# A change to a kernel

A Trainium2 kernel in Tile. Each change is traced through the code before it is run; then its result is given, and at the end why.

## The inputs

From the reference program:

~~~python
D_MODEL = 1024
BATCH = 1
SEQ = 512
DEPTH = 2
HEAD_DIM = 64
SWA_Q_HEADS = 8
SWA_KV_HEADS = 2
WINDOW = 128
BLOCK = 128
DIFF_HEADS = 4
DIFF_QK_DIM = 64
DIFF_V_DIM = 2 * DIFF_QK_DIM
D_FF = ((8 * D_MODEL // 3 + 127) // 128) * 128
CONV_WIDTH = 3
ROPE_THETA = 10000.0
EPS = 1e-6
NEG = -1e30
SWA_Q = SWA_Q_HEADS * HEAD_DIM
SWA_KV = SWA_KV_HEADS * HEAD_DIM
DIFF_Q = DIFF_HEADS * 2 * DIFF_QK_DIM
DIFF_V = DIFF_HEADS * DIFF_V_DIM
IN_COLS = SWA_Q + 2 * SWA_KV + 2 * DIFF_Q + DIFF_V
MIX_WIDTH = SWA_Q + DIFF_V
kernel_name = "hybrid_swa_sink_diffattn_convglu"
_drawn_inputs = setup_inputs
def setup_inputs(seed: int = 0) -> dict:
    key = jax.random.key(seed)
    ks = jax.random.split(key, 20)
    f32 = jnp.float32
    nrm = lambda k, shp, sc: jax.random.normal(k, shp, f32) * sc
    L = DEPTH
    return {
        "x": nrm(ks[0], (BATCH, SEQ, D_MODEL), 1.0),
        "g_attn": 1.0 + nrm(ks[1], (L, D_MODEL), 0.02),
        "w_in": nrm(ks[2], (L, D_MODEL, IN_COLS), D_MODEL ** -0.5),
        "qn_a": 1.0 + nrm(ks[3], (L, HEAD_DIM), 0.02),
        "kn_a": 1.0 + nrm(ks[4], (L, HEAD_DIM), 0.02),
        "sink": nrm(ks[5], (L, SWA_Q_HEADS), 0.5),
        "qn_b": 1.0 + nrm(ks[6], (L, DIFF_QK_DIM), 0.02),
        "kn_b": 1.0 + nrm(ks[7], (L, DIFF_QK_DIM), 0.02),
        "lq1": nrm(ks[8], (L, DIFF_QK_DIM), 0.1),
        "lk1": nrm(ks[9], (L, DIFF_QK_DIM), 0.1),
        "lq2": nrm(ks[10], (L, DIFF_QK_DIM), 0.1),
        "lk2": nrm(ks[11], (L, DIFF_QK_DIM), 0.1),
        "subln": 1.0 + nrm(ks[12], (L, DIFF_V_DIM), 0.02),
        "w_out": nrm(ks[13], (L, MIX_WIDTH, D_MODEL), MIX_WIDTH ** -0.5),
        "g_ffn": 1.0 + nrm(ks[14], (L, D_MODEL), 0.02),
        "w_up": nrm(ks[15], (L, D_MODEL, 2 * D_FF), D_MODEL ** -0.5),
        "conv_w": nrm(ks[16], (L, CONV_WIDTH, D_FF), CONV_WIDTH ** -0.5),
        "conv_b": nrm(ks[17], (L, D_FF), 0.02),
        "w_down": nrm(ks[18], (L, D_FF, D_MODEL), D_FF ** -0.5),
    }
def setup_inputs(seed=0):
    import zlib
    import numpy as np
    out = dict(_drawn_inputs(seed))
    spreads = {}
    factors = {'qn_a': 8.0,
     'kn_a': 8.0,
     'sink': 8.0,
     'qn_b': 4.513,
     'kn_b': 4.176,
     'lq1': 4.022,
     'lk2': 3.483,
     'subln': 4.042,
     'g_ffn': 3.007,
     'conv_b': 4.45}
    for name, (base, spread) in spreads.items():
        noise = np.random.default_rng([zlib.crc32(name.encode()), seed]).standard_normal(out[name].shape)
        drawn = base * np.exp(spread * noise) if base else spread * noise
        out[name] = __import__('jax').numpy.asarray(drawn.astype(out[name].dtype))
    for name, factor in factors.items():
        out[name] = (out[name] * factor).astype(out[name].dtype)
    return out
~~~

## The kernel

This version passes the check below. Parts that the changes do not touch are left out, as marked.

~~~python
import math
from contextlib import ExitStack
import numpy as np
import concourse.bass as bass
import concourse.tile as tile
from concourse import mybir
from concourse._compat import with_exitstack
F32 = mybir.dt.float32
F32R = mybir.dt.float32r
AF = mybir.ActivationFunctionType
ALU = mybir.AluOpType
AX = mybir.AxisListType.X
P = 128
S = 512
D = 1024
NK = D // P
NT = S // P
DEPTH = 2
HD = 64
D_FF = 2816
NF = D_FF // P
# ... lines 22 to 32 stand in the diff
FIRST_MM = 1
N_COL = NK + NK + 3 * NF + NF + 1
N_ROW = 4 * HD + 8 + 4 * HD
@with_exitstack
def kernel_body(
    ctx: ExitStack,
    tc: tile.TileContext,
    xT: bass.AP,
    w_in: bass.AP,
    w_out0: bass.AP,
    w_out1: bass.AP,
    w_up: bass.AP,
    w_down: tuple,
    col_par: bass.AP,
    row_par: bass.AP,
# ... lines 48 to 52 left out
):
# ... lines 54 to 56 left out
    sb = ctx.enter_context(tc.tile_pool(name="sb", bufs=1))
    ps = ctx.enter_context(tc.tile_pool(name="ps", bufs=1, space=PSUM))
    def pair(name):
        return sb.tile([P, 2, S], F32R, tag="pair", bufs=8, name=name)
    def keep(name):
        return sb.tile([P, 2, S], F32R, tag="keep", bufs=10, name=name)
    def hid(name, part):
        return sb.tile([P, S], F32R, tag=f"hid{part}", bufs=NK, name=name)
    def prob(name):
        return sb.tile([P, 2, S], F32R, tag="prob", bufs=4, name=name)
    def tmp(name, n=S):
        return sb.tile([P, S + 16], F32, tag="tmp", bufs=8, name=name)[:, :n]
    def rp(name):
        return sb.tile([P, 2, CW], F32, tag="rp", bufs=RP, name=name)
    def small(name, n):
        return sb.tile([P, n], F32, tag="small", bufs=28, name=name)
    def smp(name, n):
        return sb.tile([P, n], F32, tag="smp", bufs=SMP, name=name)
    def mm(name):
        return ps.tile([P, S], F32, tag="mm", bufs=2, name=name)
    def at(name):
        return ps.tile([P, S], F32, tag="at", bufs=2, name=name)
    def sc2(name):
        return ps.tile([P, 2, S], F32, tag="sc", bufs=1, name=name)
    def accum(name):
        return ps.tile([P, S], F32, tag="acc", bufs=1, name=name)
    def tq(name):
        return ps.tile([P, S], F32, tag="tq", bufs=1, name=name)
    cyc = {"i": 0}
    def wide(name):
        cyc["i"] += 1
        i = cyc["i"] % 5
        return sc2(name)[:, 0] if i == 4 else (mm, at)[i % 2](name)
    def turn(name):
        cyc["i"] += 1
        return (mm, at)[cyc["i"] % 2](name)
    def run(gen):
        for _ in gen:
            pass
# ... lines 96 to 113 stand in the diff
    ident = const.tile([P, P], F32, name="ident")
    cols = const.tile([P, DEPTH, N_COL + 7], F32, name="cols")
    rope_sb = const.tile([P, 2, NT, HD], F32, name="rope_sb")
    mask_sb = const.tile([P, 3 * P], F32, name="mask_sb")
    unit = const.tile([P, 16], F32, name="unit")
    ones, nhalf, warm, gate, zero = (unit[:, i:i + 1] for i in range(5))
    nc.gpsimd.memset(ones, 1.0)
    nc.gpsimd.memset(nhalf, -0.5)
    nc.gpsimd.memset(zero, 0.0)
    c0 = NK
    c1 = c0 + NK
# ... lines 125 to 127 left out
    for l in range(depth):
        for c in range(len(CHUNKS)):
            for u in range(2):
                units.append((w_in[l, c, u], (4, CW), "in" if c < EARLY_IN else "inb"))
        for d in range(4):
            units.append((w_out0[l, d], (8, P), "out"))
        for p in range(2):
            for d in range(2):
                units.append((w_out1[l, p, d], (8, P), "out"))
        for pi, (f0, f1) in enumerate(FF_PARTS):
            for f in range(f0, f1):
                for j in range(2):
                    units.append((w_up[l, f, j], (NK, P), "up"))
            for d in range(NK):
                for u in range(2):
                    units.append((w_down[pi][l, d, u], ((f1 - f0) // 2, P), "down"))
    state = {"emitted": 0, "used": 0}
    ready = []
    def emit_unit():
        i = state["emitted"]
        src, (k, n), kind = units[i]
        raw = sb.tile([P, k, n], F32, tag="wr", bufs=2, name=f"wr{i}")
        hi = sb.tile([P, k, n], F32R, tag="wh", bufs=3, name=f"wh{i}")
        lo = sb.tile([P, k, n], F32R, tag="wl", bufs=3, name=f"wl{i}")
        nc.sync.dma_start(raw, src)
        eng = nc.gpsimd if kind in ("inb", "out") else nc.vector
# ... lines 154 to 158 left out
        eng.tensor_tensor(out=lo, in0=raw, in1=hi, op=ALU.subtract)
# ... lines 160 to 166 left out
        nc.tensor.matmul(acc, lhsT=a[0], rhs=b[0], start=start, stop=False)
        nc.tensor.matmul(acc, lhsT=a[0], rhs=b[1], start=False, stop=False)
        nc.tensor.matmul(acc, lhsT=a[1], rhs=b[0], start=False, stop=stop)
    class Norm:
# ... lines 171 to 176 left out
            self.part = sb.tile([P, S], F32, tag="tab", bufs=3, name=f"{name}_sum")
        def add(self, k, x):
# ... lines 179 to 185 left out
        def square(self, k):
            sq = self.part if k == 0 else tmp(f"{self.name}_q{k}")
            nc.scalar.activation(sq, self.x[k], AF.Square, **({"scale": gate} if self.first else {}))
            if k:
                eng = nc.vector if self.first else nc.gpsimd
                eng.tensor_tensor(out=self.part, in0=self.part, in1=sq, op=ALU.add)
        def rms(self):
            acc = accum(f"{self.name}_ss")
            for t in range(NT):
                nc.tensor.matmul(acc[:, t:t + 1], lhsT=self.part[:, t * P:(t + 1) * P], rhs=ones,
                                 start=True, stop=True)
            v = small(f"{self.name}_v", NT)
            nc.vector.tensor_scalar(out=v, in0=acc[:, 0:NT], scalar1=1.0 / D, scalar2=EPS,
                                    op0=ALU.mult, op1=ALU.add)
            r = small(f"{self.name}_r", NT)
            rsqrt(r, v)
            return r
    def rsqrt(o, i):
        e = nhalf if len(i.shape) == 2 else nhalf.unsqueeze(2)
        nc.gpsimd.tensor_tensor(out=o, in0=i, in1=e.broadcast_to(list(i.shape)), op=ALU.pow)
    def split_out(hi, lo, src):
        split(nc.vector, hi, lo, src)
    nc.scalar.activation(warm, ones, AF.Copy, scale=ones)
# ... lines 209 to 217 left out
    norm = Norm(0, 0, "na0")
    first_banks = []
    for tp in range(2):
# ... lines 221 to 223 left out
    for k in range(NK):
        norm.add(k, x_sb[k])
        raw, hi, lo = (v[:, k % 4] for v in first_w[k // 4])
# ... lines 227 to 235 left out
    for k in range(NK):
        norm.square(k)
    for l in range(depth):
# ... lines 239 to 241 left out
        tabs = [None] * 4
        def make_tabs(which):
            for i in which:
                tabs[i] = sb.tile([P, 2, NT, HD], F32, tag="tab", bufs=3, name=f"tab{l}_{i}")
                g = rows[:, i * HD:(i + 1) * HD]
                nc.gpsimd.tensor_tensor(out=tabs[i][:, 0], in0=rope_sb[:, 0],
                                  in1=g.unsqueeze(1).broadcast_to([P, NT, HD]), op=ALU.mult)
                for h in range(2):
                    gs = rows[:, i * HD + 32 * (1 - h):i * HD + 32 * (1 - h) + 32]
                    nc.gpsimd.tensor_tensor(out=tabs[i][:, 1, :, 32 * h:32 * h + 32],
                                      in0=rope_sb[:, 1, :, 32 * h:32 * h + 32],
                                      in1=gs.unsqueeze(1).broadcast_to([P, NT, 32]), op=ALU.mult)
        make_tabs((1, 0))
        if l:
            make_tabs((2, 3))
        sink = rows[:, 256:264]
        nsink = sb.tile([P, 8], F32, tag="nsink", bufs=2, name=f"nsink{l}")
        nc.vector.tensor_scalar(out=nsink, in0=sink, scalar1=-1.0, scalar2=None, op0=ALU.mult)
        lv = rows[:, 264:264 + 256].rearrange("p (a b d) -> p a b d", a=2, b=2)
        lprod = tmp(f"lprod{l}")[:, :2 * HD]
        lp = lprod.rearrange("p (a d) -> p a d", a=2)
        nc.vector.tensor_tensor(out=lp, in0=lv[:, :, 0], in1=lv[:, :, 1], op=ALU.mult)
        ldot = small(f"ldot{l}", 2)
        nc.vector.tensor_reduce(out=ldot, in_=lp, axis=AX, op=ALU.add)
        lexp = small(f"lexp{l}", 2)
        nc.scalar.activation(lexp, ldot, AF.Exp)
# ... lines 268 to 276 stand in the diff
                bank = alloc(f"pj{l}_{name}_{tp}").rearrange("p (t c) -> p t c", t=2)
                bank = [bank[:, i] for i in range(2)]
                for i in range(2):
                    t = 2 * tp + i
                    for k in range(NK):
# ... lines 282 to 302 stand in the diff
            sv = smp(f"sv_{nm}", 2 * nh).rearrange("p (t h) -> p t h", t=2)
            if rq is None:
                nc.vector.tensor_scalar(out=sv, in0=ss, scalar1=1.0 / HD, scalar2=EPS, op0=ALU.mult, op1=ALU.add)
                rs = smp(f"rs_{nm}", 2 * nh).rearrange("p (t h) -> p t h", t=2)
# ... lines 307 to 336 stand in the diff
        va = (va_t[:, 0], va_t[:, 1])
# ... lines 338 to 367 stand in the diff
        for i in range(4):
            y_hi[i], y_lo[i] = ya[i // 2][0][:, i % 2], ya[i // 2][1][:, i % 2]
        def a_scores(ip, qb):
            kb0, kb1 = max(qb - 1, 0), min(qb + 2, NT)
            n = (kb1 - kb0) * P
# ... lines 373 to 381 stand in the diff
                    for g in range(2):
                        rs = slice(g * HD, (g + 1) * HD)
                        nc.tensor.matmul(sc[g][:, :n], lhsT=q[u][rs, i, qb * P:(qb + 1) * P],
                                         rhs=k[v][rs, kb0 * P:kb1 * P], start=j == 0, stop=j == 2)
                for g in range(2):
                    s = tmp(f"so_{nm}_{i}_{g}")
                    nc.vector.tensor_tensor_reduce(out=s[:, :n], in0=sc[g][:, :n], in1=mask_sb[:, m0:m0 + n],
# ... lines 389 to 395 stand in the diff
            ngm = small(f"ng_{nm}", 4)
            nc.vector.tensor_tensor(out=pairs(mx), in0=pairs(mx), in1=rq, op=ALU.mult)
            nc.vector.scalar_tensor_tensor(out=pairs(ngm), in0=pairs(mx), scalar=-1.0, in1=by_g(nsink),
# ... lines 399 to 445 stand in the diff
            v = keep(f"vb{l}_{half}_{tp}")
            vb[half, tp] = (v[:, 0], v[:, 1])
            for i in range(2):
                o = slice(i * CW, (i + 1) * CW)
                v_out(bank[i], v[:, 0, o], v[:, 1, o], 2 * tp + i)
        b_st = {}
# ... lines 452 to 501 stand in the diff
            for b in range(NT):
# ... lines 503 to 590 stand in the diff
                acc = alloc(f"wo{l}_{p}_{d}")
                for k in range(nk):
# ... lines 593 to 602 stand in the diff
                wh, wl = w[d // 4]
                for i, (a, y) in enumerate(((wh, y_hi), (wl, y_hi), (wh, y_lo))):
# ... lines 605 to 623 stand in the diff
        r_tok2 = norm.rms()
        rps = accum(f"rps{l}")
        for t in range(NT):
            nc.tensor.matmul(rps[:, t * P:(t + 1) * P], lhsT=r_tok2[:, t:t + 1].broadcast_to([P, P]), rhs=ident,
                             start=True, stop=True)
        rb = tmp(f"rb{l}")
        nc.scalar.copy(rb, rps)
        h = norm
        if l + 1 < depth:
            norm = Norm(l + 1, 0, f"na{l + 1}")
        for pi, (f0, f1) in enumerate(FF_PARTS):
            act = []
            for f in range(f0, f1):
                acc = []
                for j in range(2):
                    w = next_unit()
                    a = wide(f"up{l}_{f}_{j}")
                    for k in range(NK):
                        mm3(a, (w[0][:, k, :], w[1][:, k, :]), (h.hi[k], h.lo[k]), k == 0, k == NK - 1)
                    acc.append(a)
                g = tmp(f"gp{l}_{f}", S + 2)
                nc.gpsimd.memset(g[:, 0:1], 0.0)
                nc.gpsimd.memset(g[:, S + 1:S + 2], 0.0)
                nc.vector.tensor_tensor(out=g[:, 1:S + 1], in0=acc[0], in1=rb, op=ALU.mult)
                cv = tmp(f"cv{l}_{f}")
                cw = [cols[:, l, c1 + j * NF + f:c1 + j * NF + f + 1] for j in range(3)]
                nc.scalar.activation(cv, g[:, 1:S + 1], AF.Identity, scale=cw[1], bias=cols[:, l, c2 + f:c2 + f + 1])
                nc.vector.scalar_tensor_tensor(out=cv, in0=g[:, 0:S], scalar=cw[0], in1=cv, op0=ALU.mult, op1=ALU.add)
                nc.vector.scalar_tensor_tensor(out=cv, in0=g[:, 2:S + 2], scalar=cw[2], in1=cv, op0=ALU.mult, op1=ALU.add)
                nc.scalar.activation(cv, cv, AF.Silu)
                nc.gpsimd.tensor_tensor(out=cv, in0=cv, in1=rb, op=ALU.mult)
                nc.vector.tensor_tensor(out=cv, in0=cv, in1=acc[1], op=ALU.mult)
                a = (pair if f % 2 else keep)(f"act{l}_{f}")
                split_out(a[:, 0], a[:, 1], cv)
                act.append((a[:, 0], a[:, 1]))
            last = pi == len(FF_PARTS) - 1
            for d in range(NK):
                acc = wide(f"dn{l}_{pi}_{d}")
                nk = f1 - f0
                for k in range(nk):
# ... lines 664 to 666 left out
                    mm3(acc, (w[0][:, kk, :], w[1][:, kk, :]), act[k], k == 0, k == nk - 1)
                nc.vector.tensor_tensor(out=x_sb[d], in0=x_sb[d], in1=acc, op=ALU.add)
                if last:
                    if l + 1 < depth:
                        norm.add(d, x_sb[d])
                        if d > 1:
                            norm.square(d - 2)
                        if d == NK - 1:
                            norm.square(d - 1)
                            norm.square(d)
                    else:
                        nc.sync.dma_start(out_v[:, d], x_sb[d])
def _lay_out(inp):
    a = {k: np.asarray(v) for k, v in inp.items()}
    L = DEPTH
    o = {}
    o["xT"] = np.ascontiguousarray(a["x"][0].T)
    heads = [np.arange(h * HD, (h + 1) * HD) for h in range(8)]
    perm_a = np.concatenate([np.concatenate([heads[i], heads[4 + i]]) for i in range(4)])
# ... lines 686 to 693 stand in the diff
    w = a["w_out"][:, rows, :].reshape(L, 8, P, NK, P)
    o["w_out0"] = np.ascontiguousarray(
        w[:, :4].reshape(L, 4, P, 4, 2, P).transpose(0, 3, 2, 4, 1, 5).reshape(L, 4, P, 8, P))
    o["w_out1"] = np.ascontiguousarray(
        w[:, 4:].reshape(L, 2, 2, P, 2, 4, P).transpose(0, 1, 4, 3, 5, 2, 6).reshape(L, 2, 2, P, 8, P))
    w = a["w_up"].reshape(L, NK, P, 2, NF, P)
    o["w_up"] = np.ascontiguousarray(w.transpose(0, 4, 3, 2, 1, 5))
    w = a["w_down"].reshape(L, NF, P, NK, P)
    for i, (f0, f1) in enumerate(FF_PARTS):
        o[f"w_down{i}"] = np.ascontiguousarray(
            w[:, f0:f1].reshape(L, 2, (f1 - f0) // 2, P, NK, P).transpose(0, 4, 1, 3, 2, 5))
    col = lambda v: v.reshape(L, -1, P).transpose(2, 0, 1)
    o["col_par"] = np.ascontiguousarray(np.concatenate(
        [col(a["g_attn"]), col(a["g_ffn"]), col(a["conv_w"].reshape(L, -1)), col(a["conv_b"]), col(a["subln"])], axis=2))
    o["row_par"] = np.ascontiguousarray(np.concatenate(
        [a[n] for n in ("qn_a", "kn_a", "qn_b", "kn_b", "sink", "lq1", "lk1", "lq2", "lk2")], axis=1))
    return o
def _shape_constants():
    inv = np.float32(1.0) / (np.float32(10000.0) ** (np.arange(0, HD, 2, dtype=np.float32) / np.float32(HD)))
    ang = np.arange(S, dtype=np.float32)[:, None] * inv[None, :].astype(np.float32)
    c, s = np.cos(ang), np.sin(ang)
    tab = np.stack([np.concatenate([c, c], 1), np.concatenate([-s, s], 1)]).astype(np.float32)
    tab = np.ascontiguousarray(tab.reshape(2, NT, P, HD).transpose(2, 0, 1, 3))
    q = np.arange(P)[:, None]
    k = np.arange(P)[None, :]
    m = np.zeros((P, 3, P), np.float32)
    m[:, 0][k < q] = NEG
    m[:, 2][k > q] = NEG
    return {"rope": tab, "mask": m.reshape(P, 3 * P), "ident": np.eye(P, dtype=np.float32)}
def _build(nc, arrays, depth=DEPTH):
    ap = {n: nc.dram_tensor(n, v.shape, F32, kind="ExternalInput").ap() for n, v in arrays.items()}
    out = nc.dram_tensor("outT", (D, S), F32, kind="ExternalOutput").ap()
# ... lines 726 to 738 left out
~~~

## The check

Each version is built for the chip and then run in the instruction-level simulator with its race detector on. The run must end, and the outputs must be finite and agree with the reference within bounds. A version can fail by a data race, a semaphore race, a deadlock, NaN or inf, wrong values, a read of memory that it has not written, or a refusal by the build. The simulator fills memory that was never written with NaN and refuses most reads of bytes that still belong to an earlier tile. Tile gives a tile its slot at its first write; tiles of one tag take their slots in the order in which the code first writes them, while other ready work may be reordered; a deadlock over slots is found when the kernel is built.

## Change 1, to the kernel above

~~~diff
--- before.py
+++ after.py
@@ -22,11 +22,9 @@
 EPS = 1e-6
 NEG = -1e30
 FF_PARTS = ((0, 12), (12, 22))
-CHUNKS = ("akv", "aq0", "aq1", "bv0", "bq0", "bk0", "bv1", "bq1", "bk1")
+CHUNKS = ("akv", "aq0", "aq1", "bq0", "bk0", "bv0", "bq1", "bk1", "bv1")
 CW = 256
-ATT = 92.0
 AHEAD = 3
-LAG = 2
 RP = 4
 SMP = 12
 EARLY_IN = 4
@@ -96,18 +94,35 @@
     def chain(*gens):
         for g in gens:
             yield from g
-    def weave(*tracks):
-        live = [[g, total, 0.0, None] for g, total in tracks]
-        while live:
-            free = [v for v in live if v[3] is None or v[3]()]
-            tr = min(free, key=lambda v: v[2] / v[1])
-            try:
-                step = next(tr[0])
-                tr[3] = step if callable(step) else None
-                if tr[3] is None:
-                    tr[2] += step
-            except StopIteration:
-                live.remove(tr)
+    never = 1e9
+    clk = {"now": 0.0}
+    due = {}
+    tracks = []
+    def pause(dt):
+        t = clk["now"] + dt
+        return lambda: t
+    def when(*names):
+        return lambda: max(due.get(n, never) for n in names)
+    def mark(name, dt=0.0):
+        due[name] = clk["now"] + dt
+    def spawn(rank, gen):
+        tracks.append([rank, gen, lambda: 0.0])
+    def pump():
+        while tracks:
+            ready = [v for v in tracks if v[2]() <= clk["now"]]
+            if not ready:
+                clk["now"] = min(v[2]() for v in tracks)
+                assert clk["now"] < never
+                continue
+            tr = min(ready, key=lambda v: v[0])
+            step = next(tr[1], None)
+            if step is None:
+                tracks.remove(tr)
+            elif callable(step):
+                tr[2] = step
+            else:
+                clk["now"] += step
+                tr[2] = lambda: 0.0
     x_sb = [const.tile([P, S], F32, name=f"x{k}") for k in range(NK)]
     x_v = xT.rearrange("(k p) s -> p k s", p=P)
     out_v = out.rearrange("(k p) s -> p k s", p=P)
@@ -268,9 +283,12 @@
         nlam = sb.tile([P, 1], F32, tag="nlam", bufs=2, name=f"nlam{l}")
         nc.vector.tensor_scalar(out=nlam, in0=lexp[:, 1:2], scalar1=lexp[:, 0:1], scalar2=lam_init,
                                 op0=ALU.subtract, op1=ALU.subtract)
-        if l:
-            r_tok = norm.rms()
+        due.clear()
+        used = {"tmp": 0, "chain": 0}
+        for n in ("sc", "at0", "at1", "acc", "tq", "POOL"):
+            mark(n)
         h_in = norm
+        rt_box = [None]
         def project(name, done, alloc):
             w = [next_unit(), next_unit()]
             for tp in range(NT // 2):
@@ -282,21 +300,24 @@
                         mm3(bank[i], (h_in.hi[k][:, t * P:(t + 1) * P], h_in.lo[k][:, t * P:(t + 1) * P]),
                             (w[k // 4][0][:, k % 4, :], w[k // 4][1][:, k % 4, :]), k == 0, k == NK - 1)
                         if k % 4 == 3:
-                            if i and k == NK - 1:
-                                done(bank, tp)
-                            yield 1.3
+                            yield 1.45
+                yield lambda: 0.0 if used["chain"] < 2 else never
+                done(bank, tp)
         def scaled(name, bank, tp):
             raw = rp(name)
             for i in range(2):
-                nc.scalar.activation(raw[:, i], bank[i], AF.Copy, scale=r_tok[:, 2 * tp + i:2 * tp + i + 1])
+                nc.scalar.activation(raw[:, i], bank[i], AF.Copy, scale=rt_box[0][:, 2 * tp + i:2 * tp + i + 1])
             return raw
-        def qk_out(raw, tp, tab, dst, nm, rq):
+        def qk_out(raw, tp, tab, dst, nm, rq, flag):
             n = raw.shape[2]
             nh = n // HD
+            on_dve = nm[1] == "a"
             nm = f"{nm}{l}_{tp}"
             t2 = slice(2 * tp, 2 * tp + 2)
+            used["chain"] += 1
             sq = rp(f"sq_{nm}")[:, :, :n]
             nc.scalar.activation(sq, raw, AF.Square)
+            yield pause(1.5 * n / CW + 0.3)
             heads = lambda v: v.rearrange("p t (h d) -> p t h d", d=HD)
             ss = smp(f"ss_{nm}", 2 * nh).rearrange("p (t h) -> p t h", t=2)
             nc.vector.tensor_reduce(out=ss, in_=heads(sq), axis=AX, op=ALU.add)
@@ -307,30 +328,48 @@
             else:
                 nc.vector.tensor_scalar(out=sv, in0=ss, scalar1=EPS * HD, scalar2=None, op0=ALU.add)
                 rs = rq
-            rsqrt(rs, sv)
+            cv = tab[:, 0, t2].unsqueeze(2).broadcast_to([P, 2, nh, HD])
             tb = sq
+            eng = nc.vector if on_dve else nc.gpsimd
             for i in range(2):
                 sv_ = tab[:, 1, 2 * tp + i].rearrange("p (two d) -> p two d", two=2).unsqueeze(1).broadcast_to([P, nh, 2, 32])
-                (nc.vector if nm[1] == "a" else nc.gpsimd).tensor_tensor(
+                eng.tensor_tensor(
                     out=tb[:, i].rearrange("p (h two d) -> p h two d", two=2, d=32),
                     in0=raw[:, i].rearrange("p (h two d) -> p h two d", two=2, d=32)[:, :, ::-1, :],
                     in1=sv_, op=ALU.mult)
-            cv = tab[:, 0, t2].unsqueeze(2).broadcast_to([P, 2, nh, HD])
-            nc.gpsimd.tensor_tensor(out=heads(raw), in0=heads(raw), in1=cv, op=ALU.mult)
-            nc.gpsimd.tensor_tensor(out=raw, in0=raw, in1=tb, op=ALU.add)
+            eng.tensor_tensor(out=heads(raw), in0=heads(raw), in1=cv, op=ALU.mult)
+            eng.tensor_tensor(out=raw, in0=raw, in1=tb, op=ALU.add)
+            rsqrt(rs, sv)
+            if on_dve:
+                yield pause(0.6 + 2.8 * n / CW)
+            else:
+                due["POOL"] = max(clk["now"] + 1.0, due["POOL"]) + 1.6 + 2.6 * n / CW
+                t = due["POOL"] + 0.2
+                yield lambda: t
             if rq is None:
                 nc.vector.tensor_tensor(out=heads(raw), in0=heads(raw), in1=rs.unsqueeze(3).broadcast_to([P, 2, nh, HD]),
                                         op=ALU.mult)
+                yield pause(1.0)
+            yield when("tq")
+            due["tq"] = never
             nb = n // P
             tr = tq(f"tr_{nm}")[:, :nb * CW].rearrange("p (b q) -> p b q", b=nb)
             for b in range(nb):
                 for i in range(2):
                     nc.tensor.transpose(tr[:, b, i * P:(i + 1) * P], raw[:, i, b * P:(b + 1) * P], ident)
+            used["chain"] -= 1
+            yield 0.22 * nb
+            yield pause(0.2)
             o = slice(tp * CW, (tp + 1) * CW)
-            split_out(dst[0][:, :, o], dst[1][:, :, o], tr)
+            hi, lo = (v[:, :, o] for v in dst)
+            nc.scalar.copy(hi, tr)
+            yield pause(0.6)
+            nc.vector.tensor_tensor(out=lo, in0=tr, in1=hi, op=ALU.subtract)
+            mark("tq", 0.8)
+            mark(flag, 0.8)
         def v_out(src, hi, lo, t):
-            nc.scalar.activation(hi, src, AF.Copy, scale=r_tok[:, t:t + 1])
-            nc.vector.scalar_tensor_tensor(out=lo, in0=src, scalar=r_tok[:, t:t + 1], in1=hi,
+            nc.scalar.activation(hi, src, AF.Copy, scale=rt_box[0][:, t:t + 1])
+            nc.vector.scalar_tensor_tensor(out=lo, in0=src, scalar=rt_box[0][:, t:t + 1], in1=hi,
                                            op0=ALU.mult, op1=ALU.subtract)
         ka_t, va_t = keep(f"ka{l}"), keep(f"va{l}")
         ka = (ka_t[:, 0], ka_t[:, 1])
@@ -338,30 +377,34 @@
         def akv_done(bank, tp):
             raw = scaled(f"raw_kv{l}_{tp}", bank, tp)
             split_out(*(v[:, tp * CW:(tp + 1) * CW].rearrange("p (t d) -> p t d", t=2) for v in va), raw[:, :, P:])
-            qk_out(raw[:, :, :P], tp, tabs[1], [v.unsqueeze(1) for v in ka], "ka", None)
-        if l:
-            run(project("akv", akv_done, turn))
+            spawn(0, qk_out(raw[:, :, :P], tp, tabs[1], [v.unsqueeze(1) for v in ka], "ka", None, f"ka{tp}"))
         rqa = sb.tile([P, NT, 4, 2], F32, tag="rqa", bufs=1, name=f"rqa{l}")
         rqb = sb.tile([P, NT, 4, 2], F32, tag="rqb", bufs=1, name=f"rqb{l}")
         qa = [(pair(f"qah{l}_{i}"), pair(f"qal{l}_{i}")) for i in range(2)]
         def proj_a(i, alloc):
-            yield from project(f"aq{i}", lambda bank, tp: qk_out(
+            yield from project(f"aq{i}", lambda bank, tp: spawn(0, qk_out(
                 scaled(f"raw_qa{i}{l}_{tp}", bank, tp), tp, tabs[0], qa[i], f"qa{i}",
-                rqa[:, 2 * tp:2 * tp + 2, 2 * i:2 * i + 2, :].rearrange("p t a b -> p t (a b)")), alloc)
+                rqa[:, 2 * tp:2 * tp + 2, 2 * i:2 * i + 2, :].rearrange("p t a b -> p t (a b)"), f"qa{i}{tp}")), alloc)
         qk = {}
-        if l:
-            run(proj_a(0, turn))
-        else:
-            p0 = proj_a(0, at)
-            for _ in range(FIRST_MM):
-                next(p0)
-            r_tok = norm.rms()
-            for tp in range(2):
-                akv_done(first_banks[2 * tp:2 * tp + 2], tp)
-                next(p0)
-            make_tabs((2, 3))
-            run(p0)
-        run(proj_a(1, turn if l else lambda nm: (lambda n: sc2(n)[:, 0], turn)[int(nm[-1])](nm)))
+        def first_part():
+            if l:
+                g = project("akv", akv_done, mm)
+                for _ in range(FIRST_MM):
+                    yield next(g)
+                rt_box[0] = h_in.rms()
+                yield from g
+                yield from proj_a(0, mm)
+            else:
+                g = proj_a(0, at)
+                for _ in range(FIRST_MM):
+                    yield next(g)
+                rt_box[0] = h_in.rms()
+                akv_done(first_banks[:2], 0)
+                for _ in range(3):
+                    yield next(g)
+                akv_done(first_banks[2:], 1)
+                yield from g
+            yield from proj_a(1, mm)
         y_hi = [None] * 8
         y_lo = [None] * 8
         ya = [(keep(f"yh{l}_{i}"), keep(f"yl{l}_{i}")) for i in range(2)]
@@ -373,9 +416,14 @@
             m0 = (kb0 - qb + 1) * P
             nm = f"a{l}_{ip}_{qb}"
             q, k = qa[ip], ka
+            yield when("ka0", f"ka{(kb1 - 1) // 2}", f"qa{ip}{qb // 2}")
+            yield lambda: 0.0 if used["tmp"] <= 4 else never
+            used["tmp"] += 4
             mx = small(f"mx_{nm}", 4)
             so = []
             for i in range(2):
+                yield when("sc")
+                due["sc"] = never
                 scp = sc2(f"sc_{nm}_{i}")
                 sc = (scp[:, 0], scp[:, 1])
                 for j, (u, v) in enumerate(((0, 0), (0, 1), (1, 0))):
@@ -389,7 +437,12 @@
                                                    op0=ALU.add, op1=ALU.max, scale=1.0, scalar=-3.0e38,
                                                    accum_out=mx[:, 2 * i + g:2 * i + g + 1])
                     so.append(s)
-                yield 1.0
+                yield 0.9 * n / S + 0.1
+                mark("sc", 3.0 * n / S)
+            yield pause(2.2 * n / S)
+            spawn(0, a_soft(ip, qb, n, mx, so))
+        def a_soft(ip, qb, n, mx, so):
+            nm = f"a{l}_{ip}_{qb}"
             by_g = lambda v: v.rearrange("p (g i) -> p i g", g=2)[:, 2 * ip:2 * ip + 2, :]
             pairs = lambda v: v.rearrange("p (i g) -> p i g", g=2)
             rq = rqa[:, qb, 2 * ip:2 * ip + 2, :]
@@ -399,47 +452,74 @@
                                            op0=ALU.mult, op1=ALU.min)
             dn = small(f"dn_{nm}", 4)
             nc.vector.tensor_tensor(out=pairs(dn), in0=pairs(ngm), in1=by_g(sink), op=ALU.add)
-            es = small(f"es_{nm}", 4)
-            nc.scalar.activation(es, dn, AF.Exp)
+            yield pause(0.6)
             ls = small(f"ls_{nm}", 4)
             for i in range(4):
                 nc.scalar.activation(so[i][:, :n], so[i][:, :n], AF.Exp, bias=ngm[:, i:i + 1],
                                      scale=rqa[:, qb, 2 * ip + i // 2, i % 2:i % 2 + 1],
                                      accum_out=ls[:, i:i + 1])
+            es = small(f"es_{nm}", 4)
+            nc.scalar.activation(es, dn, AF.Exp)
+            yield pause(4 * (0.2 + 0.6 * n / S))
             nc.vector.tensor_tensor(out=ls, in0=ls, in1=es, op=ALU.add)
             rl = small(f"rl_{nm}", 4)
             nc.vector.reciprocal(rl, ls)
+            yield pause(0.5)
             for i in range(4):
                 nc.vector.tensor_scalar(out=so[i][:, :n], in0=so[i][:, :n], scalar1=rl[:, i:i + 1], scalar2=None,
                                         op0=ALU.mult)
             a_so[ip, qb] = so
+            mark(f"so{ip}{qb}", 4 * (0.15 + 0.5 * n / S))
+        def copy_out(hi, lo, src, *flags):
+            nc.scalar.copy(hi, src)
+            yield pause(0.7)
+            nc.vector.tensor_tensor(out=lo, in0=src, in1=hi, op=ALU.subtract)
+            for f in flags:
+                mark(f, 0.85)
+        turn_at = {"i": 0}
         def a_values(ip, qb):
             kb0, kb1 = max(qb - 1, 0), min(qb + 2, NT)
             nkb = kb1 - kb0
             nm = f"a{l}_{ip}_{qb}"
+            yield when(f"so{ip}{qb}")
             so = a_so.pop((ip, qb))
-            pv = accum(f"pv_{nm}")
             pb = []
             for b in range(nkb):
+                bank = f"at{turn_at['i'] % 2}"
+                turn_at["i"] += 1
+                yield when(bank)
+                due[bank] = never
                 tr = at(f"pt_{nm}_{b}")
                 for g in range(2):
                     for i in range(2):
                         o = (2 * g + i) * P
                         nc.tensor.transpose(tr[:, o:o + P], so[2 * i + g][:, b * P:(b + 1) * P], ident)
                 pt = prob(f"p_{nm}_{b}")
-                split_out(pt[:, 0], pt[:, 1], tr)
                 pb.append((pt[:, 0], pt[:, 1]))
-                yield 0.5
+                yield 0.46
+                spawn(0, copy_out(pt[:, 0], pt[:, 1], tr, bank, f"p_{nm}_{b}"))
+            used["tmp"] -= 4
+            yield when("acc")
+            due["acc"] = never
+            pv = accum(f"pv_{nm}")
             for b in range(nkb):
+                yield when(f"p_{nm}_{b}")
                 kb = kb0 + b
                 mm3(pv, (va[0][:, kb * P:(kb + 1) * P], va[1][:, kb * P:(kb + 1) * P]), pb[b],
                     b == 0, b == nkb - 1)
-                yield 0.65
-            for g in range(2):
-                rs = slice(g * HD, (g + 1) * HD)
-                o = slice(qb * P, (qb + 1) * P)
-                split_out(ya[ip][0][rs, :, o], ya[ip][1][rs, :, o],
-                          pv[rs, g * 2 * P:(g + 1) * 2 * P].rearrange("p (a q) -> p a q", q=P))
+                yield 0.7
+            o = slice(qb * P, (qb + 1) * P)
+            halves = [[v[rs, :, o] for v in ya[ip]] + [pv[rs, g * 2 * P:(g + 1) * 2 * P].rearrange("p (a q) -> p a q", q=P)]
+                      for g in range(2) for rs in [slice(g * HD, (g + 1) * HD)]]
+            for hi, lo, src in halves:
+                nc.scalar.copy(hi, src)
+            spawn(0, a_low(ip, qb, halves))
+        def a_low(ip, qb, halves):
+            yield pause(0.6)
+            for hi, lo, src in halves:
+                nc.vector.tensor_tensor(out=lo, in0=src, in1=hi, op=ALU.subtract)
+            mark("acc", 1.0)
+            mark(f"y{ip}{qb}", 1.0)
         a_so = {}
         vb = {}
         def bv_done(half, bank, tp):
@@ -452,50 +532,73 @@
         def b_scores(half, qb, j):
             h = 2 * half + j
             qp, i = qb // 2, 2 * j + qb % 2
+            yield when(f"bq{half}{qp}", f"bk{half}0", f"bk{half}1")
+            yield lambda: 0.0 if used["tmp"] <= 4 else never
+            used["tmp"] += 2
             if i == 0:
                 b_st[half, qp] = small(f"bl{l}_{half}_{qp}", 8)
-            lsum = b_st[half, qp][:, 2 * i:2 * i + 2]
             nm = f"b{l}_{h}_{qb}"
-            mx = small(f"mx_{nm}", 2)
-            rq = rqb[:, qb, h, :]
             q, k = qk[half]
-            e = []
+            yield when("sc")
+            due["sc"] = never
             scp = sc2(f"sc_{nm}")
             sc = (scp[:, 0], scp[:, 1])
-            for i, (u, v) in enumerate(((0, 0), (0, 1), (1, 0))):
+            for m, (u, v) in enumerate(((0, 0), (0, 1), (1, 0))):
                 for c in range(2):
                     rs = slice(c * HD, (c + 1) * HD)
                     nc.tensor.matmul(sc[c], lhsT=q[u][rs, j, qb * P:(qb + 1) * P], rhs=k[v][rs, j, :],
-                                     start=i == 0, stop=i == 2)
+                                     start=m == 0, stop=m == 2)
+            yield 0.9
+            spawn(0, b_soft(half, qb, j, scp, b_st[half, qp][:, 2 * i:2 * i + 2]))
+        def b_soft(half, qb, j, scp, lsum):
+            h = 2 * half + j
+            nm = f"b{l}_{h}_{qb}"
+            rq = rqb[:, qb, h, :]
+            mx = small(f"mx_{nm}", 2)
             nc.vector.tensor_reduce(out=mx, in_=scp, axis=AX, op=ALU.max)
             nc.vector.scalar_tensor_tensor(out=mx, in0=mx, scalar=-1.0, in1=rq, op0=ALU.mult, op1=ALU.mult)
+            yield pause(1.6)
+            e = []
             for c in range(2):
                 e.append(tmp(f"e_{nm}_{c}"))
-                nc.scalar.activation(e[c], sc[c], AF.Exp, bias=mx[:, c:c + 1], scale=rq[:, c:c + 1],
+                nc.scalar.activation(e[c], scp[:, c], AF.Exp, bias=mx[:, c:c + 1], scale=rq[:, c:c + 1],
                                      accum_out=lsum[:, c:c + 1])
-                yield 0.65
+            mark("sc", 2.1)
+            yield pause(2.1)
             rl = small(f"rl_{nm}", 1)
             nc.vector.reciprocal(rl, lsum[:, 1:2])
             al = small(f"al_{nm}", 1)
             nc.vector.tensor_scalar(out=al, in0=lsum[:, 0:1], scalar1=rl, scalar2=nlam,
                                     op0=ALU.mult, op1=ALU.mult)
             nc.vector.scalar_tensor_tensor(out=e[0], in0=e[1], scalar=al, in1=e[0], op0=ALU.mult, op1=ALU.add)
+            used["tmp"] -= 1
             b_st[half, qb, j] = e[0]
+            mark(f"e{half}{qb}{j}", 1.3)
         def b_weights(half, qb, j):
             h = 2 * half + j
+            yield when(f"e{half}{qb}{j}")
             w = b_st.pop((half, qb, j))
             if qb % 2 == 0:
                 b_st[half, j, "w"] = [prob(f"w{n}_b{l}_{h}_{qb}").rearrange("p a (b q) -> p (a b) q", b=2)
                                       for n in "hl"]
             wt = b_st[half, j, "w"]
-            tr = (mm if half and j else at)(f"wt_b{l}_{h}_{qb}")
+            bank = f"at{turn_at['i'] % 2}"
+            turn_at["i"] += 1
+            yield when(bank)
+            due[bank] = never
+            tr = at(f"wt_b{l}_{h}_{qb}")
             for b in range(NT):
                 nc.tensor.transpose(tr[:, b * P:(b + 1) * P], w[:, b * P:(b + 1) * P], ident)
+            used["tmp"] -= 1
+            yield 0.46
             o = slice(qb % 2 * P, qb % 2 * P + P)
-            split_out(wt[0][:, :, o], wt[1][:, :, o], tr.rearrange("p (b q) -> p b q", b=NT))
-            yield 0.5
+            spawn(0, copy_out(wt[0][:, :, o], wt[1][:, :, o], tr.rearrange("p (b q) -> p b q", b=NT), bank,
+                              f"w{half}{qb}{j}"))
         def b_values(half, qp, j):
+            yield when(f"w{half}{2 * qp}{j}", f"w{half}{2 * qp + 1}{j}", f"vb{half}")
             if j == 0:
+                yield when("acc")
+                due["acc"] = never
                 b_st[half, qp, "acc"] = accum(f"yb{l}_{half}_{qp}")
             yb = b_st[half, qp, "acc"][:, j * CW:(j + 1) * CW]
             wt = b_st.pop((half, j, "w"))
@@ -503,88 +606,94 @@
                 vh, vl = (v[:, b % 2 * CW + j * P:b % 2 * CW + j * P + P] for v in vb[half, b // 2])
                 mm3(yb, (vh, vl), (wt[0][:, b], wt[1][:, b]), b == 0, b == NT - 1)
                 if b % 2:
-                    yield 0.7
+                    yield 0.73
         def b_norm(half, qp):
             nm = f"yb{l}_{half}_{qp}"
             yb = b_st.pop((half, qp, "acc"))
+            used["tmp"] += 2
+            sq = tmp(f"sq_{nm}")
+            nc.scalar.activation(sq, yb, AF.Square)
             y = tmp(f"y_{nm}")
             nc.scalar.activation(y, yb, AF.Copy, scale=cols[:, l, c3:c3 + 1])
-            sq = tmp(f"sq_{nm}")
-            nc.scalar.activation(sq, yb, AF.Square)
+            mark("acc", 1.5)
             le = small(f"le_{nm}", 4)
             lsum = b_st.pop((half, qp)).rearrange("p (i c) -> p i c", c=2)[:, :, 0]
             nc.vector.scalar_tensor_tensor(out=le, in0=lsum, scalar=EPS / (1.0 - lam_init) ** 2, in1=lsum,
                                            op0=ALU.mult, op1=ALU.mult)
-            yield 0.2
+            yield pause(0.9)
+            yield when("tq")
+            due["tq"] = never
             ss = tq(f"ss_{nm}")
             for i in range(4):
                 nc.tensor.matmul(ss[:, i:i + 1], lhsT=sq[:, i * P:(i + 1) * P], rhs=ones, start=True, stop=True)
+            used["tmp"] -= 1
+            yield 0.9
+            yield pause(0.2)
             rr = small(f"rr_{nm}", 4)
             nc.vector.scalar_tensor_tensor(out=rr, in0=ss[:, :4], scalar=1.0 / (P * (1.0 - lam_init) ** 2), in1=le,
                                            op0=ALU.mult, op1=ALU.add)
             rsqrt(rr, rr)
-            yield 0.5
+            mark("tq", 0.4)
+            yield pause(1.7)
+            yield when("tq")
+            due["tq"] = never
             rt = tq(f"rt_{nm}")
             for i in range(4):
                 nc.tensor.matmul(rt[:, i * P:(i + 1) * P], lhsT=rr[:, i:i + 1].broadcast_to([P, P]), rhs=ident,
                                  start=True, stop=True)
+            yield 0.9
+            yield pause(0.2)
             nc.vector.tensor_tensor(out=y, in0=y, in1=rt, op=ALU.mult)
+            mark("tq", 0.8)
+            yield pause(0.8)
             if qp == 0:
                 yh, yl = keep(f"yh{l}_b{half}"), keep(f"yl{l}_b{half}")
                 b_st[half, "y"] = (yh, yl)
                 for j in range(2):
                     y_hi[4 + 2 * half + j], y_lo[4 + 2 * half + j] = yh[:, j], yl[:, j]
             yh, yl = (v[:, :, qp * CW:(qp + 1) * CW] for v in b_st[half, "y"])
-            split_out(yh, yl, y.rearrange("p (j q) -> p j q", j=2))
-            b_st["yb", half, qp] = True
-            yield 0.5
-        def attend():
-            seq = [("a", qb, ip) for ip in range(2) for qb in range(NT)]
-            seq += [(half, 2 * qp + i, j) for half in range(2) for qp in range(2) for j in range(2) for i in range(2)]
-            waiting, norms = [], []
-            def values():
-                kind, qb, j = waiting.pop(0)
-                if kind == "a":
-                    yield from a_values(j, qb)
-                    if (qb, j) == (NT - 1, 1):
-                        b_st["ya"] = True
-                    return
-                yield from b_weights(kind, qb, j)
-                if norms:
-                    yield from norms.pop(0)
+            used["tmp"] -= 1
+            yield from copy_out(yh, yl, y.rearrange("p (j q) -> p j q", j=2), f"yb{half}{qp}")
+        a_seq = [(ip, qb) for ip in range(2) for qb in range(NT)]
+        b_seq = [(half, 2 * qp + i, j) for half in range(2) for qp in range(2) for j in range(2) for i in range(2)]
+        def all_scores():
+            for ip, qb in a_seq:
+                yield from a_scores(ip, qb)
+            mark("a_scored")
+            for half, qb, j in b_seq:
+                yield from b_scores(half, qb, j)
+        def all_values():
+            for ip, qb in a_seq:
+                yield from a_values(ip, qb)
+            for half, qb, j in b_seq:
+                yield from b_weights(half, qb, j)
                 if qb % 2:
-                    yield from b_values(kind, qb // 2, j)
+                    yield from b_values(half, qb // 2, j)
                     if j:
-                        g = b_norm(kind, qb // 2)
-                        yield next(g)
-                        norms.append(g)
-            for kind, qb, j in seq:
-                if kind == "a":
-                    yield from a_scores(j, qb)
-                else:
-                    if (qb, j) == (0, 0):
-                        yield lambda: ("done", kind) in qk
-                    yield from b_scores(kind, qb, j)
-                waiting.append((kind, qb, j))
-                while len(waiting) > (1 if kind == "a" else LAG):
-                    yield from values()
-            while waiting:
-                yield from values()
-            while norms:
-                yield from norms.pop(0)
+                        yield lambda: 0.0 if used["tmp"] <= 6 else never
+                        spawn(0, b_norm(half, qb // 2))
         def proj_b(half):
+            if half:
+                yield when("a_scored")
+            elif l == 0:
+                make_tabs((2, 3))
             qk[half] = ((pair(f"bqh{l}_{half}"), pair(f"bql{l}_{half}")), (pair(f"bkh{l}_{half}"), pair(f"bkl{l}_{half}")))
+            yield from project(f"bq{half}", lambda bank, tp: spawn(0, qk_out(
+                scaled(f"raw_bq{half}{l}_{tp}", bank, tp), tp, tabs[2], qk[half][0], f"bq{half}",
+                rqb[:, 2 * tp:2 * tp + 2, 2 * half:2 * half + 2, :].rearrange("p t a b -> p t (a b)"),
+                f"bq{half}{tp}")), mm)
+            yield from project(f"bk{half}", lambda bank, tp: spawn(0, qk_out(
+                scaled(f"raw_bk{half}{l}_{tp}", bank, tp), tp, tabs[3], qk[half][1], f"bk{half}", None,
+                f"bk{half}{tp}")), mm)
             yield from project(f"bv{half}", lambda bank, tp: bv_done(half, bank, tp), mm)
-            yield from project(f"bq{half}", lambda bank, tp: qk_out(
-                scaled(f"raw_bq{half}{l}_{tp}", bank, tp), tp, tabs[2], qk[half][0], f"bq{half}",
-                rqb[:, 2 * tp:2 * tp + 2, 2 * half:2 * half + 2, :].rearrange("p t a b -> p t (a b)")), mm)
-            yield from project(f"bk{half}", lambda bank, tp: qk_out(
-                scaled(f"raw_bk{half}{l}_{tp}", bank, tp), tp, tabs[3], qk[half][1], f"bk{half}", None), mm)
-            qk["done", half] = True
+            mark(f"vb{half}", 2.0)
         norm = Norm(l, c0, f"nf{l}")
+        def add_x(d, acc, o):
+            yield pause(0.3)
+            nc.vector.tensor_tensor(out=x_sb[d][:, o], in0=x_sb[d][:, o], in1=acc, op=ALU.add)
         def out_pass(p, alloc):
             k0, nk = ((0, 4), (4, 2))[p]
-            yield lambda: ("ya" if p == 0 else ("yb", 0, 1)) in b_st
+            yield when(*([f"y{ip}{qb}" for ip, qb in a_seq] if p == 0 else ["yb00", "yb01"]))
             for d in range(NK):
                 if d * nk % 8 == 0:
                     w = next_unit()
@@ -593,10 +702,10 @@
                     kk = d * nk % 8 + k
                     mm3(acc, (w[0][:, kk, :], w[1][:, kk, :]), (y_hi[k0 + k], y_lo[k0 + k]), k == 0, k == nk - 1)
                     if k % 2:
-                        yield 1.3
-                nc.vector.tensor_tensor(out=x_sb[d], in0=x_sb[d], in1=acc, op=ALU.add)
+                        yield 1.4
+                spawn(0, add_x(d, acc, slice(0, S)))
         def out_last(half, w, alloc):
-            yield lambda: ("yb", 1, half) in b_st
+            yield when(f"yb1{half}")
             o = slice(half * CW, (half + 1) * CW)
             for d in range(NK):
                 acc = alloc(f"wo{l}_2_{half}_{d}")[:, :CW]
@@ -605,19 +714,28 @@
                     for k in range(2):
                         nc.tensor.matmul(acc, lhsT=a[:, 2 * d % 8 + k, :], rhs=y[6 + k][:, o],
                                          start=i + k == 0, stop=i + k == 3)
-                nc.vector.tensor_tensor(out=x_sb[d][:, o], in0=x_sb[d][:, o], in1=acc, op=ALU.add)
-                yield 0.65
-                if half:
+                if not half:
+                    yield 0.75
+                    spawn(0, add_x(d, acc, o))
+                else:
+                    nc.vector.tensor_tensor(out=x_sb[d][:, o], in0=x_sb[d][:, o], in1=acc, op=ALU.add)
                     norm.add(d, x_sb[d])
                     if d > 1:
                         norm.square(d - 2)
         w_last = []
-        def out_tail():
-            yield lambda: ("yb", 1, 0) in b_st
+        def filler():
+            yield from first_part()
+            yield from proj_b(0)
+            yield from proj_b(1)
+            yield from out_pass(0, mm)
+            yield from out_pass(1, mm)
+            yield when("yb10")
             w_last.extend([next_unit(), next_unit()])
             yield from out_last(0, w_last, mm)
-        weave((attend(), ATT),
-              (chain(proj_b(0), proj_b(1), out_pass(0, mm), out_pass(1, mm), out_tail()), 98.6))
+        spawn(2, all_scores())
+        spawn(1, all_values())
+        spawn(3, filler())
+        pump()
         run(out_last(1, w_last, wide))
         norm.square(NK - 2)
         norm.square(NK - 1)
@@ -686,8 +804,8 @@
     qb0, kb0, vb0 = 768, 1280, 1792
     order = np.concatenate([
         np.arange(512, 768), perm_a,
-        np.arange(vb0, vb0 + 256), np.arange(qb0, qb0 + 256), np.arange(kb0, kb0 + 256),
-        np.arange(vb0 + 256, vb0 + 512), np.arange(qb0 + 256, qb0 + 512), np.arange(kb0 + 256, kb0 + 512)])
+        np.arange(qb0, qb0 + 256), np.arange(kb0, kb0 + 256), np.arange(vb0, vb0 + 256),
+        np.arange(qb0 + 256, qb0 + 512), np.arange(kb0 + 256, kb0 + 512), np.arange(vb0 + 256, vb0 + 512)])
     w = a["w_in"][:, :, order].reshape(L, 2, 4, P, len(CHUNKS), CW)
     o["w_in"] = np.ascontiguousarray(w.transpose(0, 4, 1, 3, 2, 5))
     rows = np.concatenate([perm_a, np.arange(512, 1024)])
~~~

### Trace

1. Hunks, in order.
 - Constants: `CHUNKS` puts bq, bk, bv in that order; `ATT` and `LAG` go.
 - `weave` becomes a trace-time scheduler (`spawn`, `pump`, `due`, `used`).
 - `rms` moves into `first_part` and fills `rt_box`.
 - `project` gates `done` on `used["chain"] < 2`.
 - `qk_out` becomes a generator touching rp (4), smp (12), tq (1).
 - Scores, softmax and values split into tracks touching sc (1), tmp (8), at (2), prob (4), acc (1), small (28).
 - `proj_b` writes pair (8), keep (10) and, for l == 0, tab (3).
 - `add_x` is delayed; `_lay_out` permutes columns.

2. Do weights still match their names? Units are consumed by position: akv, aq0, aq1, then bq0, bk0, bv0, bq1, bk1, bv1. `proj_b` calls bq, bk, bv. `order` lists `qb0`, `kb0`, `vb0`, then each +256. All three agree. `out_pass(0)` takes a unit at d = 0, 2, 4, 6 (4 units), `out_pass(1)` at d = 0, 4 (2), and `w_last` takes 2, which matches 4 + 2 + 2.

3. Can the pump stall at `assert clk["now"] < never`? Every yield is a number or a callable, and `None` arises only at exhaustion. `first_part` at l = 0 takes one `next(g)` and then three more. `project` yields 1.45 at k = 3 and 7 for i = 0, 1, so those four are exactly the numbers of tp = 0; the gate comes inside `yield from g`. `rt_box[0]` is set before `akv_done` and before any gate of g is passed. At l = 1, `rms` follows the first yield, before the fourth, so `scaled` reads a set box.

4. Flag names. `a_scores` waits for `ka0`, `ka{(kb1-1)//2}` and `qa{ip}{qb//2}`; at qb = 3 these are ka0, ka1, qa01, which `qk_out` marks for tp = 0 and 1. `b_scores` waits for `bq{half}{qp}` and both bk flags, all marked. `b_values` waits for `w{half}{2qp}{j}`, its odd partner and `vb{half}`; `copy_out` and `proj_b` mark them. `out_pass(0)` waits for eight `y{ip}{qb}`, marked in `a_low`. `yb00`, `yb01`, `yb10` come from `copy_out` in `b_norm`. No wait lacks a marker.

5. rp and smp. Each chain holds raw and sq, so two chains hold 4 = RP. The ungated `akv_done` calls at l = 0 make at most 2, and the following `aq0` done is gated. A spawned chain has rank 0 and increments before the rank 3 filler resumes. The decrement follows the transposes, raw's last read. smp needs at most 3 per chain, 6 against 12.

6. tmp, 8 slots. `a_scores` enters at used <= 4 and adds 4: trips (0,0), (0,1) make 8, and (0,2) waits for `a_values(0,0)` to subtract after its transposes. `b_scores` enters at <= 4 and adds 2, so 6 at most. `b_norm` is spawned at <= 6 and adds 2, so 8.
 The suspicious line is `used["tmp"] -= 1` before `yield from copy_out(...)`, since y is read again by the subtract 0.7 later. Could a ninth tile enter? Scores can raise the count only to 6, so with y there are 7. Another `b_norm` comes only four weights steps and two value passes after this one's spawn, likely past that window. Even then the subtract on y needs no new tmp tile, so no cycle forms.

7. Can the tmp gates stall each other? Values consume in the same order as scores. A count that is not `b_norm`'s belongs to scores whose e exists or is being made, and values free it in order; the values gate at 6 can be kept shut only by `b_norm` counts, and `b_norm` waits for tq alone. Each tq taker marks tq again after its read. The gates always open.

8. PSUM. sc, acc and tq set `due[...] = never` straight after the wait, and `ready` is rebuilt on every trip, so one holder exists. sc is marked after the reduces, or after both Exp calls in `b_soft`; acc after the subtract, or after Square and Copy in `b_norm`.
 at is less tidy: `proj_a(0, at)` at l = 0 ignores `at0` and `at1`. If transposes were traced while its tp = 1 bank is open, their write would wait for a release through `done` or `copy_out`. Neither needs a later at tile, so the slots drain.

9. mm with `add_x`. In `out_pass(1)`, add_x(d) starts only after the matmuls of d+1 and then pauses 0.3; the filler can trace d+2 first, a third tile over 2 slots. Its first write waits for the read of d, which needs only x_sb[d] and the finished bank. That is no cycle. `pump` ends only with `tracks` empty, so all adds are traced before `out_last(1)`.

10. pair: qa takes 4, half 0 takes 4, and half 1 waits for `a_scored`, after which qa has no readers, so 8 holds.
 keep: ka, va, ya 4, vb0 2 make 8. vb1 comes after `a_scored` (ka free), so 9. yh_b0/yl_b0 come after all `a_values` (va free): ya 4 + vb0 2 + vb1 2 + 2 = 10, exactly the limit. yh_b1/yl_b1 come after half 0's values free vb0: 10 again at most.

11. tab, 3 slots: part, tab1, tab0. At l = 0 `make_tabs((2, 3))` runs in `proj_b(0)`, after `rms` frees part and the ka chains free tab1. At l = 1 tabs 2 and 3 precede `rms` in code; tab2 waits for part, read by matmuls that touch no later tab tile, and tab3 waits for the ka chains, likewise. The nf part is first written after `pump`.

12. prob: at most 3 per `a_values`, released by its mm3 calls before the next block's transposes; b uses 2 per j and finishes them in `b_values`. small: r_tok, a few mx/ngm/dn/ls/es/rl sets of 6, and two or three bl stay below 28.

13. Data and operands. In `qk_out` the moved `rsqrt(rs, sv)` still precedes the multiply by `rs` and the flag gating readers of rqa/rqb. It runs on gpsimd over SBUF only. The new gpsimd/vector `eng` operands raw, tb and tab are SBUF, and PSUM reads are by `nc.scalar.copy` and `nc.vector`, as the Trainium skill's PSUM page permits. The vector subtract has one PSUM input. j = 0's group in yb ends before j = 1's start clears the bank's bits, which that page says leaves data intact. Keys in `b_st` do not clash: `(half, j, "w")` is set again for the next qp only after `b_values` has popped it.

14. The rest of the order. `h_in` is captured before `norm` is rebound, so `rms` reads the right sum. `y_hi[4..7]` is filled before the yb flags. The body of `split` is left out, but the replacing copy and subtract give hi + lo = src by themselves.

15. Forecast: no failure follows from the printed lines. The riskiest new access is the late read of y after its count is dropped, closed by `used["tmp"] <= 4` in `b_scores`; next is keep at exactly 10, closed by `a_scored` and the order of `all_values`. Remaining doubt lies in slot deadlock at build.

Verdict before the run: it passes the check (chance of passing: 84 in 100).

### Result

The version passed the check. It also gave the right result on a Trainium2 chip.

## Why change 1 passed

A near version read memory that it had not written, or went out of bounds:

~~~text
RuntimeError: Attempt to read data for sbuf tensor nf0_sum_323 (id: 75) accessed memory that's uninitialized
~~~

From that version to this one (the hunks that bear on the fault; 4 others are left out):

~~~diff
--- before.py
+++ after.py
@@ -389,5 +392,5 @@
                 for _ in range(FIRST_MM):
                     yield next(g)
-                rt_box[0] = norm.rms()
+                rt_box[0] = h_in.rms()
                 yield from g
                 yield from proj_a(0, mm)
@@ -396,9 +399,9 @@
                 for _ in range(FIRST_MM):
                     yield next(g)
-                rt_box[0] = norm.rms()
-                for tp in range(2):
-                    akv_done(first_banks[2 * tp:2 * tp + 2], tp)
+                rt_box[0] = h_in.rms()
+                akv_done(first_banks[:2], 0)
+                for _ in range(3):
                     yield next(g)
-                make_tabs((2, 3))
+                akv_done(first_banks[2:], 1)
                 yield from g
             yield from proj_a(1, mm)
~~~

The easiest place to break was the first norm's sum. `first_part` is a generator: its body runs only inside `pump()`. Before that, `norm = Norm(l, c0, f"nf{l}")` has already rebound `norm` to the feed-forward norm. Python looks the name up when the body runs, so `norm.rms()` there would read the new object's `part`. That tile is first written by `norm.square` in or after `out_last(1, ...)`, past `pump()`.

The near version had exactly `rt_box[0] = norm.rms()` in both branches. Its message names `nf0_sum_323`. `self.part` is named `f"{name}_sum"` and the rebound norm is `nf0`, so the matmuls of `rms` read a sum nobody had written. The l = 0 branch meets it first.

Here both branches say `rt_box[0] = h_in.rms()`. `h_in = norm` stands before the rebinding and is not reassigned until the next layer's setup, so `rms` reads the attention norm's sum, filled by `norm.square` for every k. The deciding rule comes from the code, with the simulator's refusal of unwritten memory shown by the message. The other differing lines do not choose which sum is read.

The trace in hindsight. The forecast was right. Step 14 decided it: "`h_in` is captured before `norm` is rebound". It gave this one sentence, and step 15 ranked y's late read and keep at 10 as riskier.

Recounted: four yields for tp = 0 (1 + 3), 4 + 2 + 2 output units, rp 4, smp 6 of 12, tmp 8, keep 10. 

Step 12's "stay below 28" rested on an estimate, not a count; step 11's tab3 closure leans on gpsimd work being reordered, since `rms` needs a later gpsimd `rsqrt`. The pass settles both doubts for this build, along with the third mm tile of step 9 and the at tiles of step 8.

To carry over. When straight-line code moves into a generator or closure that runs later, check every outer name it reads for a rebinding between its definition and its run. Then name which object's tile is read, and who has written it by then.
